# A change to a kernel

A Trainium2 kernel in raw Bass. Each change is traced through the code before it is run; then its result is given, and at the end why.

## The inputs

From the reference program:

~~~python
D_MODEL = 1024
BATCH = 1
SEQ = 256
DEPTH = 2
N_MIXERS = 2
N_A_LAYERS = (DEPTH + 1) // 2
N_B_LAYERS = DEPTH // 2
ATT_HEADS = 16
ATT_KV_HEADS = 4
HEAD_DIM = D_MODEL // ATT_HEADS
GROUP = ATT_HEADS // ATT_KV_HEADS
IDX_HEADS = 8
IDX_DIM = 64
TOPK_MAX = 256
Q_BLOCK = 128
ROPE_THETA = 10000.0
Q_COLS = ATT_HEADS * HEAD_DIM
KV_COLS = ATT_KV_HEADS * HEAD_DIM
IQ_COLS = IDX_HEADS * IDX_DIM
IK_COLS = IDX_DIM
IW_COLS = IDX_HEADS
IN_COLS = Q_COLS + 2 * KV_COLS + IQ_COLS + IK_COLS + IW_COLS
RWKV_HEAD = 64
RWKV_HEADS = D_MODEL // RWKV_HEAD
DECAY_LORA = 64
ICL_LORA = 64
GATE_LORA = 160
LNX_EPS = 64e-5
D_FF = 4 * D_MODEL
NORM_EPS = 1e-6
N_MIXERS_2 = 4
CONV_WIDTH = 3
CONV_DIM = D_MODEL
DIL_WINDOWS = (128, 512, 2048)
DIL_RATES = (1, 4, 16)
DIL_HEADS = 8
DIL_HEAD_DIM = D_MODEL // DIL_HEADS
DIL_DIM = DIL_HEADS * DIL_HEAD_DIM
SWA_HALF = 128
SWA_Q_HEADS = 16
SWA_KV_HEADS = 4
SWA_HEAD_DIM = 64
SWA_DIM = SWA_Q_HEADS * SWA_HEAD_DIM
DIFF_HEADS = 8
def setup_inputs(seed=0):
    out = dict(first_inputs(seed))
    for name, value in second_inputs(seed + 1).items():
        if name != "x":
            out[name + "_2"] = value
    return out
def setup_inputs(seed=0):
    import zlib
    import numpy as np
    out = dict(_drawn_inputs(seed))
    spreads = {}
    factors = {'rwkv_w1': 8.0,
     'rwkv_w2': 8.0,
     'rwkv_a0': 3.184,
     'rwkv_a1': 3.501,
     'rwkv_a2': 3.645,
     'rwkv_k_k': 4.519,
     'rwkv_k_a': 4.311,
     'rwkv_r_k': 3.441,
     'rwkv_lnx_w': 7.426,
     'rwkv_lnx_b': 7.47,
     'norm_g_2': 5.55,
     'final_g_2': 2.829}
    for name, (base, spread) in spreads.items():
        noise = np.random.default_rng([zlib.crc32(name.encode()), seed]).standard_normal(out[name].shape)
        drawn = base * np.exp(spread * noise) if base else spread * noise
        out[name] = __import__('jax').numpy.asarray(drawn.astype(out[name].dtype))
    for name, factor in factors.items():
        out[name] = (out[name] * factor).astype(out[name].dtype)
    return out
~~~

## The kernel

This version passes the check below. Parts that the changes do not touch are left out, as marked.

~~~python
from contextlib import ExitStack
import numpy as np
import concourse.bass as bass
from concourse import mybir
F32 = mybir.dt.float32
F32R = mybir.dt.float32r
BF16 = mybir.dt.bfloat16
ACT = mybir.ActivationFunctionType
ALU = mybir.AluOpType
AX = mybir.AxisListType
P = 128
SEQ = 256
TILES = SEQ // P
D = 1024
KT = D // P
# ... lines 16 to 41 left out
RN = 64
PAIRS = D // P
CHUNK = 64
CHUNKS = SEQ // CHUNK
DECAY_SCALE = -float(np.exp(-0.5))
LNX_EPS = 64e-5
LORA, GLORA = 64, 160
# ... lines 49 to 105 left out
def program(nc, A, out):
    parts, parts_bf = shape_constants()
    with ExitStack() as keep:
        def sem(name):
            return keep.enter_context(nc.semaphore(name))
# ... lines 111 to 128 left out
        X = sb("X", [P, TILES, D])
# ... lines 130 to 140 left out
        half_neg = sb("half_neg", [P, 2])
        less_k_a = sb("less_k_a", [P, KT])
        per_head = sb("per_head", [P, SEQ])
        view, at = {}, 0
# ... lines 145 to 148 left out
        at = 0
# ... lines 150 to 164 left out
        def xn_plan(t):
            t("xn_under", [P, 3 * KT * SEQ])
            return t("xn", [P, TILES, D])
        xn = scope(xn_plan)
        def mixer_plan(t):
            g2 = t("g2", [GHALF, 2, D])
            t("act_hi0_lo0_under", [P, 2 * KT * SEQ])
            return dict(g2=g2, vT=t("vT", [P, PAIRS, SEQ]), a=t("a", [P, PAIRS, SEQ]))
        mixer = scope(mixer_plan)
# ... lines 174 to 179 left out
        def dsa_plan(t):
            return dict(
# ... lines 182 to 190 left out
                rden=t("rden", [P, 2, GROUP]), o=t("o_dsa", [P, TILES, D]),
                w_idx=t("w_idx", [P, KT, 2 * HD + IDX_HEADS]),
            )
        def mlp_plan(t):
            return dict(relu=t("ff_relu", [P, 2, BLOCK]), sq=t("ff_sq", [P, 2, BLOCK]),
                        mod_w=t("mod_w", [P, 3, D]),
                        mod_all=t("mod_all", [P, 3 * D]),
                        hi=t("ff_hi", [P, 2, 4, SEQ], F32R), lo=t("ff_lo", [P, 2, 4, SEQ], F32R))
        def rwkv_plan(t):
            over = dict(rr=t("rr", [P, PAIRS, SEQ]), k=t("k_r", [P, PAIRS, SEQ]), bk=t("bk", [P, PAIRS, CHUNKS, 2, CHUNK]),
                        uv=t("uv", [P, PAIRS, CHUNKS, 2, RN]), gmid=t("gmid", [GHALF, 2, SEQ]), pc=t("pc", [P, PAIRS, CHUNKS]),
                        v_mean=t("v_mean", [P, PAIRS, CHUNKS]))
            flat = over["bk"][:, :, :, :, :].rearrange("p a c s t -> p (a c s t)")
            over["ka"] = flat[:, 2 * D:4 * D].rearrange("p (a t) -> p a t", t=SEQ)
            over["raw_kk"] = flat[:, 0:2 * D].rearrange("p (a t) -> p a t", t=SEQ)
            over["kk_square"] = over["ka"]
            free = over["uv"][:, :, :, :, :].rearrange("p a c s t -> p (a c s t)")
            over["f_w"], over["f_a"] = (free[:, 2 * D * n:2 * D * (n + 1)].rearrange("p (k t) -> p k t", t=SEQ) for n in range(2))
            over["y"], over["g"] = over["bk"][:, :, :, 0, :], over["bk"][:, :, :, 1, :]
            with ExitStack() as s:
                t2 = room(s)
                over.update(hT=t2("hT", [P, KT, SEQ + 1]), xx=t2("xx", [P, KT, SEQ]),
                            w1=t2("w1", [P, KT, LORA]), a1=t2("a1", [P, KT, LORA]), w2a2=t2("w2a2", [P, D]),
                            mid=t2("mid", [P, SEQ]), g1=t2("g1", [P, KT, GLORA]))
            for n in ("kk", "pinv", "cum", "sg"):
                over[n] = t(n, [P, PAIRS, SEQ])
            over["state"] = over["cum"][:, 0:4, :].rearrange("p a t -> p (a t)").rearrange("p (s a n) -> p s a n", s=2, a=PAIRS)
            return over
        def conv_plan(t):
            return dict(xin=t("xin", [P, 4, SEQ]), t=t("tpad", [P, 4, SEQ + 2]), cv=t("cv", [P, 4, SEQ]),
                        sz=t("sz", [P, 4, SEQ]), y=t("y_conv", [P, 4, SEQ]),
                        tmp=t("gated_conv", [P, 2, BLOCK]))
        def dil_plan(t):
            return dict(qk=t("qk", [P, 2 * DIL_GROUPS * DIL_HEADS, SEQ]), v=t("v_dil", [P, TILES, D]),
                        z=t("z_dil", [P, TILES, D]), xs=t("xs_d", [P, 2, BLOCK]), rot=t("rot_d", [P, 2, BLOCK]))
# ... lines 226 to 230 left out
        S = scope(dsa_plan)
        M = scope(mlp_plan)
        R = scope(rwkv_plan)
        MIXED = (act_f, R["f_w"], R["f_a"], R["rr"], act_f, act_f)
        less = mixer["vT"]
# ... lines 236 to 269 left out
        mod_full, mod_ready = sem("mod_full"), sem("mod_ready")
        up_relu, up_sq, mid_hi, mid_lo = sem("up_relu"), sem("up_sq"), sem("mid_hi"), sem("mid_lo")
# ... lines 272 to 278 stand in the diff
        k_early = sem("k_early")
        lora2_full, lora2_ready, ka_ready, k_ready = (sem(n) for n in ("lora2_full", "lora2_ready", "ka_ready", "k_ready"))
        cum_ready, cum_less, exp_step, decay_ready = (sem(n) for n in ("cum_ready", "cum_less", "exp_step", "decay_ready"))
        v_means, v_step, vT_full, vT_ready, v_centred = (sem(n) for n in ("v_means", "v_step", "vT_full", "vT_ready", "v_centred"))
        glora_full, glora_ready, gain_ready = sem("glora_full"), sem("glora_ready"), sem("gain_ready")
        less_ready = sem("less_k_a_ready")
        b_ready, b_late, operands, operands_late = sem("b_ready"), sem("b_late"), sem("scan_operands"), sem("scan_operands_late")
# ... lines 286 to 311 left out
        HALVES = (slice(0, BLOCK), slice(BLOCK, D))
# ... lines 313 to 318 left out
        def number(base, k, it, turn=8):
            return base + k if it is None else it * turn + (base + k)
        @block.sync
        def _(sp):
            def load(base, k, src, it=None, turn=8):
# ... lines 324 to 327 left out
                if len(src.shape) == 3:
                    dst = dst.rearrange("p (k n) -> p k n", k=src.shape[1])
                sp.dma_start(dst, src).then_inc(loaded[slot], 16)
# ... lines 331 to 392 left out
        def _(pool):
            def root(n, i):
                pool.wait_ge(sums_full, TILES * n + i + 1)
                pool.tensor_tensor(rstd[:, i:i + 1], total[:, i:i + 1], half_neg[:, i:i + 1], ALU.pow).then_inc(rstd_ready, 1)
# ... lines 397 to 399 left out
            def mid_root():
                pool.wait_ge(mid_total, 2)
                pool.tensor_tensor(mid_rstd, mid_sum, half_neg[:, :], ALU.pow).then_inc(mid_rooted, 1)
# ... lines 403 to 426 left out
            def load_lora():
                pool.wait_ge(x_updated, 4)
                pool.memset(R["hT"][:, :, 0:1], 0.0).then_inc(hT_edge, 1)
                for name in ("w1", "a1", "g1"):
                    pool.dma_start(R[name][:], A[f"rwkv_{name}"][0].rearrange("(k p) n -> p k n", p=P)).then_inc(lora_loaded, 16)
                for name, rows in (("w2", slice(0, LORA)), ("a2", slice(LORA, P))):
                    pool.dma_start(R["w2a2"][rows, :], A[f"rwkv_{name}"][0]).then_inc(lora_loaded, 16)
            def load_g2():
                pool.wait_ge(lora_full, 2)
                g2 = A["rwkv_g2"][0]
                pool.dma_start(mixer["g2"][:, :, :], g2.rearrange("(m p) n -> p m n", p=GHALF)).then_inc(g2_loaded, 16)
            halves = (slice(0, RN), slice(RN, P))
            def centre_values(half):
                at = slice(4 * half, 4 * half + 4)
                for h, rows in enumerate((slice(RN, P), slice(0, RN))):
                    v = R["uv"][rows, at, :, h, :].rearrange("p a c n -> p (a c) n")
                    mean = R["v_mean"][rows, at, :].rearrange("p a c -> p (a c)").unsqueeze(2).broadcast_to([RN, 4 * CHUNKS, RN])
                    pool.tensor_tensor(v, v, mean, ALU.add).then_inc(v_centred, 1)
                pool.wait_ge(v_centred, 2 * half + 2)
            def bonus_products(half):
                at = slice(4 * half, 4 * half + 4)
                for h, rows in enumerate(halves):
                    pool.tensor_tensor(R["k"][rows, at, :].rearrange("p a (c t) -> p (a c) t", t=CHUNK),
                                       R["rr"][rows, at, :].rearrange("p a (c t) -> p (a c) t", t=CHUNK),
                                       R["bk"][rows, at, :, 1 - h, :].rearrange("p a c t -> p (a c) t"), ALU.mult).then_inc(bonus_step, 1)
# ... lines 452 to 457 left out
            def late_operands():
                at = slice(4, 8)
                pool.tensor_tensor(R["kk"][:, at, :], R["kk"][:, at, :], R["sg"][:, at, :], ALU.mult)
                pool.tensor_tensor(R["rr"][:, at, :], R["rr"][:, at, :], R["cum"][:, at, :], ALU.mult).then_inc(late_step, 1)
                pool.wait_ge(late_step, 1)
                for h, rows in enumerate(halves):
                    for slot, src in ((h, mixer["a"]), (1 - h, R["k"])):
                        pool.tensor_tensor(R["bk"][rows, at, :, slot, :].rearrange("p a c t -> p (a c) t"),
                                                  src[rows, at, :].rearrange("p a (c t) -> p (a c) t", t=CHUNK),
                                           R["pinv"][rows, at, :].rearrange("p a (c t) -> p (a c) t", t=CHUNK), ALU.mult).then_inc(operands_late, 1)
# ... lines 468 to 475 stand in the diff
                pool.tensor_tensor(R["k"][:, at, :], R["k"][:, at, :], R["ka"][:, at, :], ALU.mult).then_inc(k_ready, 1)
# ... lines 477 to 483 stand in the diff
                weigh_bonus(0)
                pool.wait_ge(decay_ready, 2)
# ... lines 486 to 491 stand in the diff
                pool.wait_ge(glora_ready, 4)
                for pair in range(PAIRS):
                    gained = pool.tensor_scalar(mixer["a"][:, pair, :], glora[:, pair, :], LNX_W[:, pair:pair + 1], None, ALU.mult)
                gained.then_inc(gain_ready, 1)
                for b, u in ((0, 0), (2, 0), (1, 1), (3, 1)):
                    at = slice(2 * b, 2 * b + 2)
                    pool.wait_ge(bonus_taken, 2 * u + b // 2 + 1)
                    for pair in (2 * b, 2 * b + 1):
                        moved = pool.tensor_scalar(mixer["vT"][:, pair, :], mixer["vT"][:, pair, :], LNX_B[:, pair:pair + 1], None, ALU.add)
                    moved.then_inc(late_step, 1)
                    pool.wait_ge(late_step, 2 + 2 * u + b // 2)
                    pool.tensor_tensor(mixer["vT"][:, at, :], mixer["vT"][:, at, :], glora[:, at, :], ALU.mult).then_inc(offset_ready, 1)
                pool.wait_ge(gain_ready, 1)
                for c in range(CHUNKS):
# ... lines 506 to 510 left out
                    pool.tensor_tensor(R["pinv"][:, :, c * CHUNK:(c + 1) * CHUNK], R["y"][:, :, c, :],
                                       mixer["a"][:, :, c * CHUNK:(c + 1) * CHUNK], ALU.mult).then_inc(y_gained, 1)
# ... lines 513 to 516 left out
            pool.memset(half_neg[:, :], -0.5).then_inc(half_ready, 1)
# ... lines 518 to 531 left out
        def _(act):
# ... lines 533 to 547 left out
            def square(src, junk, to, sem_, count):
                act.wait_ge(sem_, count)
                act.activation(junk, src, ACT.Square, scale=D ** -0.5, accum_out=to).then_inc(squared, 1)
# ... lines 551 to 582 left out
            def late_loads():
# ... lines 584 to 587 left out
                for l in range(2):
                    act.dma_start(gate[:, l, :], A["b_mod_2"][l, 2 * D:3 * D].partition_broadcast(P)).then_inc(gate_loaded, 16)
# ... lines 590 to 712 left out
            def rwkv_in():
# ... lines 714 to 718 left out
                def leave(n):
                    act.wait_ge(granule_used, base + PER_BLOCK * (n + 1))
                    c, half = n // 2, n % 2
                    for j in range(2):
                        src = bank[2 * half + j][:, :]
                        if c < 2:
                            at = 4 * half + 2 * j
                            dst, src = R["k" if c == 0 else "rr"][:, at:at + 2, :], src.rearrange("p (k t) -> p k t", k=2)
                            act.activation(dst, src, ACT.Copy).then_inc(rkv_copied, 1)
# ... lines 728 to 740 left out
                for b in range(4):
                    act.wait_ge(turned, 4 * 3 + b + 1)
                    for kk in range(2):
                        kt = 2 * b + kk
                        moved = act.activation(R["hT"][:, kt, 1:SEQ + 1], bank[RKV_TURN[b]][:, kk * SEQ:(kk + 1) * SEQ], ACT.Copy, scale=MIXER[1][:, kt:kt + 1])
# ... lines 746 to 749 left out
                def splits(first, last):
                    for k in range(first, last):
                        split_hi(base, k)
                def keep_a(half):
                    act.wait_ge(less_ready, 1)
                    act.wait_ge(kk_sums, 1)
                    act.wait_ge(lora2_ready, 4 * half + 4)
                    for pair in range(4 * half, 4 * half + 4):
                        kept = act.activation(R["ka"][:, pair, :], mixer["a"][:, pair, :], ACT.Identity, bias=less_k_a[:, pair:pair + 1], scale=K_A[:, pair:pair + 1])
                    kept.then_inc(ka_ready, 1)
                def open_gates(half):
                    for pair in range(4 * half, 4 * half + 4):
                        act.wait_ge(lora2_full, 2 * (pair // 2) + 2)
                        src = slice(pair % 2 * SEQ, (pair % 2 + 1) * SEQ)
                        for j, (bias, dst) in enumerate(((W0, less), (A0, mixer["a"]))):
                            sg = act.activation(dst[:, pair, :], bank[4 + 2 * (pair % 4 // 2) + j][:, src], ACT.Sigmoid, bias=bias[:, pair:pair + 1])
                        sg.then_inc(lora2_ready, 1)
                splits(4, 8)
                leave(0)
                splits(8, 11)
                round_mix(1, (0, 1))
                splits(11, 12)
# ... lines 772 to 774 left out
                act.activation(R["mid"][0:LORA, :], bank[4][0:LORA, 0:SEQ], ACT.Tanh).then_inc(mid_ready, 1)
                act.activation(R["mid"][LORA:P, :], bank[4][LORA:P, 0:SEQ], ACT.Copy).then_inc(mid_ready, 1)
                splits(12, 13)
                round_mix(2, (0, 1))
                splits(13, 14)
                round_mix(2, (2, 3))
                splits(14, 16)
                leave(2)
                splits(16, 18)
                act.wait_ge(kk_made, 1)
                act.activation(R["kk_square"], R["raw_kk"], ACT.Square).then_inc(kk_squared, 1)
                splits(18, 20)
# ... lines 787 to 799 stand in the diff
                at = slice(4 * half, 4 * half + 4)
                act.wait_ge(cum_less, half + 1)
                act.activation(R["sg"][:, at, :], less[:, at, :], ACT.Exp, scale=DECAY_SCALE)
                act.activation(R["pinv"][:, at, :], R["cum"][:, at, :], ACT.Exp, scale=-DECAY_SCALE).then_inc(exp_step, 1)
                act.wait_ge(exp_step, 2 * half + 1)
                act.activation(R["cum"][:, at, :], R["cum"][:, at, :], ACT.Exp, scale=DECAY_SCALE).then_inc(exp_step, 1)
                act.wait_ge(exp_step, 2 * half + 2)
                act.activation(R["pc"][:, at, :], R["cum"][:, at, :].rearrange("p a (c t) -> p a c t", c=CHUNKS)[:, :, :, CHUNK - 1], ACT.Copy).then_inc(decay_ready, 1)
            def root(count):
                act.wait_ge(sums_ready, count)
                act.activation(per_head[:, :], per_head[:, :], ACT.Sqrt).then_inc(rw_root, 1)
            def rwkv_mid():
                for b in range(4):
                    act.wait_ge(glora_full, b + 1)
                    act.activation(glora[:, 2 * b:2 * b + 2, :], bank[b][:, :].rearrange("p (k t) -> p k t", k=2), ACT.Copy).then_inc(glora_ready, 1)
            def copy_values():
                for b in range(4):
                    act.wait_ge(vT_full, b + 1)
                    act.activation(mixer["vT"][:, 2 * b:2 * b + 2, :], bank[4 + b][:, :].rearrange("p (k t) -> p k t", k=2), ACT.Copy).then_inc(vT_ready, 1)
# ... lines 819 to 1012 left out
        def _(dve):
# ... lines 1014 to 1034 left out
            def scale_turned(n, b, dst, g, ready, shift=None, banks=(4, 5, 6, 7)):
                dve.wait_ge(turned, 4 * n + b + 1)
                for kk in range(2):
                    kt = 2 * b + kk
                    src = bank[banks[b]][:, kk * SEQ:(kk + 1) * SEQ]
# ... lines 1040 to 1081 left out
            def add_tile(name, n, i, l=None, tmp=None):
# ... lines 1083 to 1087 left out
                to, src = X[:, i, at], bank[2 * n + i][:, :]
                if l is not None:
# ... lines 1090 to 1092 left out
                    dve.tensor_tensor(tmp[:, i, :], src, gate[:, l, at], ALU.mult).then_inc(x_step, 1)
                    dve.wait_ge(x_step, step + 1)
                    src = tmp[:, i, :]
                dve.tensor_tensor(to, to, src, ALU.add).then_inc(x_updated, 1)
# ... lines 1097 to 1104 left out
            def dsa():
# ... lines 1106 to 1182 left out
                def output(u):
# ... lines 1184 to 1186 left out
                    dve.tensor_tensor(S["o"][:, i, n * SEQ:(n + 1) * SEQ].rearrange("p (c d) -> p c d", c=GROUP),
                                      bank[6 + slot][:, 0:GROUP * HD].rearrange("p (c d) -> p c d", c=GROUP),
                                      S["rden"][:, slot, :].unsqueeze(2).broadcast_to([P, GROUP, HD]), ALU.mult).then_inc(o_ready, 1)
# ... lines 1190 to 1282 left out
            def gate_rows(l, banks=(5, 3)):
                dve.wait_ge(gate_loaded, 32)
                for n, b in enumerate(banks):
# ... lines 1286 to 1291 stand in the diff
                dve.wait_ge(hT_edge, 1)
                def mix_part(pos, *parts):
# ... lines 1294 to 1304 left out
                def splits(first, last):
                    for k in range(first, last):
                        split_lo(base, k)
                def sum_decays(half):
                    at = slice(4 * half, 4 * half + 4)
                    for pair in range(4 * half, 4 * half + 4):
                        dve.wait_ge(lora2_ready, pair + 1)
                        sc = dve.tensor_tensor_scan(R["cum"][:, pair, :], view["keep"], less[:, pair, :], 0.0, ALU.mult, ALU.add)
                    sc.then_inc(cum_ready, 1)
                    dve.wait_ge(cum_ready, half + 1)
                    dve.tensor_tensor(less[:, at, :], R["cum"][:, at, :], less[:, at, :], ALU.subtract).then_inc(cum_less, 1)
# ... lines 1316 to 1327 left out
                splits(4, 6)
                mix_part(1, 0, 1)
                splits(6, 7)
                mix_part(1, 2, 3)
                splits(7, 8)
                mix_part(2, 0, 1, 2, 3)
                mix_part(3, 0, 1)
                splits(8, 9)
# ... lines 1336 to 1338 left out
                splits(9, 10)
                mix_part(3, 3)
                rest_part(1, 2, 3)
                splits(10, 11)
                dve.wait_ge(mix_lo, 4)
                mix_part(4, 0, 1)
                splits(11, 12)
                mix_part(4, 2, 3)
                splits(12, 13)
                rest_part(2, 0, 1, 2, 3)
                splits(13, 14)
                dve.wait_ge(rkv_copied, 4)
                dve.tensor_tensor(R["raw_kk"], R["k"][:, :, :], K_K.unsqueeze(2).broadcast_to([P, PAIRS, SEQ]), ALU.mult).then_inc(kk_made, 1)
                splits(14, 15)
                dve.wait_ge(mix_lo, 12)
                mix_part(5, 0, 1)
                splits(15, 16)
                mix_part(5, 2, 3)
# ... lines 1357 to 1369 stand in the diff
                at = slice(4 * half, 4 * half + 4)
                for h, rows in enumerate((slice(RN, P), slice(0, RN))):
                    dve.tensor_reduce(R["v_mean"][rows, at, :].rearrange("p a c -> p (a c)"),
                                      R["uv"][rows, at, :, h, :].rearrange("p a c n -> p (a c) n"), AX.X, ALU.add).then_inc(v_step, 1)
                dve.wait_ge(v_step, 2 * half + 2)
                dve.tensor_scalar(R["v_mean"][:, at, :], R["v_mean"][:, at, :], -1.0 / RN, None, ALU.mult).then_inc(v_means, 2)
# ... lines 1376 to 1394 stand in the diff
                def pairs_of(b):
# ... lines 1396 to 1417 stand in the diff
                    def done(u, name):
                        dve.wait_ge(sc_dve[u], at_dve(it, name))
# ... lines 1420 to 1423 left out
                    for u in range(2):
# ... lines 1425 to 1428 left out
                        dve.transpose(m.rearrange("p j t -> p (j t)"), n.rearrange("p j t -> p (j t)")).then_inc(sc_dve[u], 1)
                        for w in range(2):
# ... lines 1431 to 1436 stand in the diff
                        product(u, "keys")
                        dve.tensor_tensor(scan[u]["keys"][:, :, :], tiles(4 * u), all_tiles(key_mask), ALU.mult).then_inc(sc_dve[u], 1)
# ... lines 1439 to 1449 left out
                    if it == SCAN_TURNS - 1:
                        for u in range(2):
                            for half in range(2):
# ... lines 1453 to 1455 left out
                                dve.tensor_tensor(mixer["vT"][:, at, :], mixer["vT"][:, at, :], bank[4 * u + 2 + half][:, :].rearrange("p (k t) -> p k t", k=2), ALU.mult).then_inc(bonus_taken, 1)
# ... lines 1457 to 1467 left out
                    for u in range(2):
                        product(u, "solved")
                        pair = 4 * it + 2 * u + 1
                        for h, rows in enumerate(halves):
# ... lines 1472 to 1474 left out
                    for u in range(2):
# ... lines 1476 to 1478 left out
                        r = R["rr"][:, at, CHUNK:SEQ]
                        dve.tensor_tensor(r, r, bank[4 * u + 1][:, 0:6 * CHUNK].rearrange("p (a t) -> p a t", a=2), ALU.add).then_inc(sc_dve[u], 1)
                        product(u, "flow")
                        dve.tensor_tensor(R["kk"][:, at, CHUNK:3 * CHUNK].rearrange("p a (c t) -> p a c t", c=2),
                                          bank[4 * u + 2][:, 0:4 * CHUNK].rearrange("p (a c t) -> p a c t", a=2, c=2),
                                          unit.unsqueeze(1).unsqueeze(1).broadcast_to([P, 2, 2, RN]), ALU.add).then_inc(sc_dve[u], 1)
                        dve.tensor_tensor(R["g"][:, at, 0:3, :], bank[4 * u + 3][:, 0:6 * CHUNK].rearrange("p (a c t) -> p a c t", a=2, c=3),
                                          R["pc"][:, at, 0:3].unsqueeze(3).broadcast_to([P, 2, 3, RN]), ALU.mult).then_inc(sc_dve[u], 1)
            def rwkv_out():
# ... lines 1488 to 1497 left out
                for c in range(1, CHUNKS - 1):
                    dve.wait_ge(chain_full, c)
                    st = state[:, c - 1, :, :]
                    dve.tensor_tensor(st, rows(c - 1), R["pc"][:, :, c:c + 1].broadcast_to([P, PAIRS, RN]), ALU.mult).then_inc(chain_scaled, 1)
# ... lines 1502 to 1507 left out
                dve.wait_ge(var_full, 2)
                dve.tensor_scalar(per_head[:, :], bank[4][:, 0:SEQ], 1.0 / RN, LNX_EPS, ALU.mult, ALU.add).then_inc(sums_ready, 1)
# ... lines 1510 to 1516 stand in the diff
                    dve.wait_ge(mix_hi, 12 + b + 1)
                    dve.tensor_tensor(act_lo[0][at], act_f[at], act_hi[0][at].bitcast(F32), ALU.subtract).then_inc(mix_lo, 1)
                dve.wait_ge(y_gained, CHUNKS)
                for b in range(4):
                    at = slice(2 * b, 2 * b + 2)
                    dve.wait_ge(spread_full, 1)
                    dve.tensor_tensor(act_f[:, at, :], R["pinv"][:, at, :], bank[4 + b][:, :].rearrange("p (k t) -> p k t", k=2), ALU.mult).then_inc(out_step, 1)
                    dve.wait_ge(out_step, b + 1)
                    dve.tensor_tensor(act_f[:, at, :], act_f[:, at, :], mixer["vT"][:, at, :], ALU.add).then_inc(mixed, 1)
# ... lines 1526 to 1658 left out
                dve.wait_ge(rstd_ready, TILES * 4 + i + 1)
                for cols in HALVES:
                    dve.scalar_tensor_tensor(xn[:, i, cols], X[:, i, cols], rstd[:, i:i + 1], scale_row[:, cols], ALU.mult, ALU.mult).then_inc(out_ready, 1)
# ... lines 1662 to 1668 stand in the diff
            conv()
            dilated()
        @block.tensor
        def _(pe):
            def token_tile(i, slot, hi, lo, kts, n, dst, first, last):
                for kk, kt in enumerate(kts):
                    at = slice(kk * n, (kk + 1) * n)
                    x_hi, x_lo = hi[:, kt, i * P:(i + 1) * P], lo[:, kt, i * P:(i + 1) * P]
                    begin, end = first and kk == 0, last and kk == len(kts) - 1
# ... lines 1678 to 1686 left out
            def feature_granule(g, slot, hi, lo, q, banks, groups=range(4), inc=True):
                if inc:
                    pe.wait_ge(lo_ready, g + 1)
                for f in groups:
                    dst = banks[f // 2][:, (f % 2) * SEQ:(f % 2 + 1) * SEQ]
                    for kk in range(2):
                        kt = 2 * q + kk
                        at = slice(kk * BLOCK + f * P, kk * BLOCK + (f + 1) * P)
                        begin = q == 0 and kk == 0 and f % 2 == 0
                        end = q == PER_BLOCK - 1 and kk == 1
# ... lines 1697 to 1709 left out
            def turn(n, src):
                for i in range(TILES):
                    for b in range(4):
                        for kk in range(2):
                            kt = 2 * b + kk
                            mm = pe.transpose(bank[4 + b][:, (kk * TILES + i) * P:(kk * TILES + i + 1) * P],
                                              src[:, i, kt * P:(kt + 1) * P], ident)
# ... lines 1717 to 1934 left out
            def rwkv_in():
# ... lines 1936 to 1940 left out
                def lora_decay_and_rate():
                    pe.wait_ge(mod_ready, 4)
                    pe.wait_ge(mixed, 12)
                    for kt in range(KT):
                        for m, rows in enumerate((slice(0, LORA), slice(LORA, P))):
                            mm = pe.matmul(bank[4][rows, 0:SEQ], R[("w1", "a1")[m]][:, kt, :], MIXED[1 + m][:, kt, :],
# ... lines 1947 to 1956 left out
                def second_lora(half):
                    if half == 0:
                        pe.wait_ge(mid_ready, 2)
                    else:
                        pe.wait_ge(lora2_ready, 4)
                    for pair in range(4 * half, 4 * half + 4):
                        for j, rows in enumerate((slice(0, LORA), slice(LORA, P))):
                            mm = pe.matmul(bank[4 + 2 * (pair % 4 // 2) + j][:, pair % 2 * SEQ:(pair % 2 + 1) * SEQ], R["w2a2"][rows, pair * P:(pair + 1) * P],
                                           R["mid"][rows, :], start=True, stop=True)
                        mm.then_inc(lora2_full, 1)
                pe.wait_ge(lora_loaded, 16 * 5)
                for n in range(6):
# ... lines 1969 to 1974 left out
                    if n == 4:
                        pe.wait_ge(mid_ready, 3)
                        pe.wait_ge(sums_ready, 1)
                    for q in range(PER_BLOCK):
# ... lines 1979 to 1981 left out
                        if c < 2:
                            feature_granule(g, g % RING, hi, lo, q, banks)
# ... lines 1984 to 1989 stand in the diff
                        lora_gate()
                        pe.wait_ge(kk_squared, 1)
# ... lines 1992 to 1997 stand in the diff
                for par in range(2):
                    for g in range(4):
                        mm = pe.matmul(bank[b][32 * g:32 * g + 32, at], head_of[:, par, :], values[:, 2 * g + par, at], start=par == 0, stop=par == 1)
                return mm
            def spread(first):
                for par in range(2):
                    for g in range(4):
                        group = slice(32 * g, 32 * g + 32)
# ... lines 2006 to 2014 stand in the diff
                    for j in range(2):
                        at, dst = slice((2 * b + j) * P, (2 * b + j + 1) * P), bank[b][:, j * SEQ:(j + 1) * SEQ]
                        for m in range(2):
                            mm = pe.matmul(dst, mixer["g2"][:, m, at], R["gmid"][:, m, :], start=m == 0, stop=m == 1)
                    mm.then_inc(glora_full, 1)
            def turn_values():
                for b in range(4):
                    pe.wait_ge(kk_ready, b + 1)
                    for j in range(2):
                        for c in range(CHUNKS):
                            for h, rows in enumerate(halves):
                                values = halves[1 - h]
# ... lines 2027 to 2029 left out
            def scan_loop():
                tiles = [(p, c, h) for p in range(2) for c in range(CHUNKS) for h in range(2)]
                for it in range(SCAN_TURNS):
# ... lines 2033 to 2036 left out
                    def kk(u, p, c, h):
                        return R["kk"][halves[h], 4 * it + 2 * u + p, c * CHUNK:(c + 1) * CHUNK]
                    def bk(u, p, c, h, slot):
                        return R["bk"][halves[h], 4 * it + 2 * u + p, c, slot, :]
                    def tile(u, name, p, c, h):
                        return scan[u][name][halves[h], 4 * p + c, :]
                    def each(u, b, left, right):
                        for p, c, h in tiles:
                            at = (4 * p + c) * CHUNK
                            mm = pe.matmul(bank[4 * u + b][halves[h], at:at + CHUNK], left(u, p, c, h), right(u, p, c, h), start=True, stop=True)
# ... lines 2047 to 2053 left out
                    def B(u, p, c, h):
                        return bk(u, p, c, h, h)
                    for u in range(2):
                        if it == 0:
                            pe.wait_ge(operands, u + 1)
# ... lines 2059 to 2143 left out
                    for u in range(2):
                        def both(p, c, h):
                            return R["uv"][:, 4 * it + 2 * u + p, c, h, :]
                        def keys(p, c, h):
                            return scan[u]["tok"][:, 4 * p + c, h * RN:(h + 1) * RN]
                        def removed(p, c, h):
                            return scan[u]["keys"][halves[h], 4 * p + c, :]
                        def put(b, n, h, left, right):
                            return pe.matmul(bank[4 * u + b][halves[h], n * CHUNK:(n + 1) * CHUNK], left, right, start=True, stop=True)
# ... lines 2153 to 2163 left out
                        for p, c, h in tiles:
                            if c:
                                mm = put(1, 3 * p + c - 1, h, removed(p, c, h), scan[u]["reads"][halves[h], 4 * p + c, h, :])
                        mm.then_inc(sc_pe[u], 1)
                        for p, c, h in tiles:
                            if 1 <= c < CHUNKS - 1:
                                mm = put(2, 2 * p + c - 1, h, removed(p, c, h), keys(p, c, h)[halves[h], :])
                        mm.then_inc(sc_pe[u], 1)
            def rwkv_out():
                def chunk_products(b, left, right):
                    for pair in range(PAIRS):
                        for at in halves:
                            mm = pe.matmul(bank[b][at, pair * RN:(pair + 1) * RN], left(at, pair), right(at, pair), start=True, stop=True)
# ... lines 2177 to 2184 left out
                for c in range(1, CHUNKS):
                    if c > 1:
                        pe.wait_ge(chain_ready, c - 1)
                    if c < CHUNKS - 1:
                        chunk_products(c - 1, chunk(R["kk"], c), states(c)).then_inc(chain_full, 1)
                    if c > 2:
                        pe.wait_ge(y_ready, c - 2)
                    chunk_products(2 + c % 2, states(c), chunk(R["rr"], c)).then_inc(y_full, 1)
# ... lines 2193 to 2199 stand in the diff
                    for q in range(PER_BLOCK):
                        if n == 0:
                            pe.wait_ge(mix_lo, 12 + q + 1)
# ... lines 2203 to 2207 left out
            def conv():
# ... lines 2209 to 2212 left out
                for half in range(2):
                    for n, (left, count) in enumerate(((conv_x, 1), (conv_t, 1), (conv_b, 1), (conv_z, 2))):
# ... lines 2215 to 2320 left out
~~~

## The check

Each version is built for the chip and then run in the instruction-level simulator with its race detector on. The run must end, and the outputs must be finite and agree with the reference within bounds. A version can fail by a data race, a semaphore race, a deadlock, NaN or inf, wrong values, a read of memory that it has not written, or a refusal by the build. The simulator fills memory that was never written with NaN and refuses most reads of bytes that still belong to an earlier tile.

## Change 1, to the kernel above

~~~diff
--- before.py
+++ after.py
@@ -272,7 +272,6 @@
         ff_opened = sem("ff_opened")
         hT_edge, shifted, mixed, mix_hi, mix_lo = (sem(n) for n in ("hT_edge", "shifted", "mixed", "mix_hi", "mix_lo"))
         hT_ready, rkv_copied, lora_full, mid_ready = (sem(n) for n in ("hT_ready", "rkv_copied", "lora_full", "mid_ready"))
-        kk_inverse = sem("kk_inverse")
         kk_made, kk_squared, kk_sums, kk_spread, kk_ready = (sem(n) for n in ("kk_made", "kk_squared", "kk_sums", "kk_spread", "kk_ready"))
         sums_ready, rw_root, rw_inverse = sem("head_sums_ready"), sem("head_roots"), sem("head_inverses")
         square_step = sem("square_rstd_step")
@@ -468,8 +467,6 @@
             def rwkv():
                 at = slice(4, 8)
                 load_g2()
-                pool.wait_ge(sums_ready, 1)
-                pool.tensor_tensor(per_head[:, :], per_head[:, :], half_neg[:, 0:1].broadcast_to([P, SEQ]), ALU.pow).then_inc(kk_inverse, 1)
                 pool.wait_ge(operands, 2)
                 pool.wait_ge(ka_ready, 2)
                 pool.wait_ge(kk_made, 1)
@@ -477,7 +474,7 @@
                 pool.wait_ge(kk_ready, 4)
                 pool.tensor_tensor(mixer["a"][:, at, :], mixer["a"][:, at, :], R["kk"][:, at, :], ALU.mult).then_inc(b_late, 1)
                 pool.wait_ge(b_late, 1)
-                pool.wait_ge(v_means, 4)
+                pool.wait_ge(v_means, 2)
                 pool.wait_ge(vT_full, 4)
                 centre_values(0)
                 bonus_products(0)
@@ -486,6 +483,7 @@
                 pool.wait_ge(k_ready, 1)
                 late_operands()
                 pool.wait_ge(operands_late, 4)
+                pool.wait_ge(v_means, 4)
                 centre_values(1)
                 bonus_products(1)
                 weigh_bonus(1)
@@ -787,13 +785,15 @@
                 leave(3)
                 act.wait_ge(lora_full, 2)
                 act.activation(R["gmid"][:, :, :], bank[0][0:GHALF, :].rearrange("p (m t) -> p m t", m=2), ACT.Sigmoid).then_inc(mid_ready, 1)
+                root(1)
                 open_gates(0)
                 keep_a(0)
-                splits(20, 24)
+                splits(20, 21)
+                decays(0)
+                splits(21, 24)
                 leave(4)
                 open_gates(1)
                 keep_a(1)
-                decays(0)
                 leave(5)
                 decays(1)
             def decays(half):
@@ -1286,6 +1286,7 @@
                     dve.wait_ge(mod_full, 4 * l + 3 + n)
                     to = gate[:, l, n * BLOCK:(n + 1) * BLOCK]
                     dve.tensor_tensor(to, to, bank[b][:, :], ALU.add).then_inc(mod_ready, 1)
+            halves = (slice(0, RN), slice(RN, P))
             def rwkv_in():
                 base = STREAM["rkv"]
                 hT, xx = R["hT"], R["xx"]
@@ -1357,13 +1358,25 @@
                 splits(16, 20)
                 dve.wait_ge(kk_sums, 1)
                 dve.tensor_scalar(per_head[:, :], bank[1][:, 0:SEQ], 1e-24, None, ALU.max).then_inc(sums_ready, 1)
+                invert(1)
                 sum_decays(0)
-                splits(20, 22)
+                splits(20, 21)
+                for b in range(4):
+                    final_kk(b)
+                dve.wait_ge(kk_ready, 2)
+                at = slice(0, 4)
+                dve.tensor_tensor(mixer["a"][:, at, :], mixer["a"][:, at, :], R["kk"][:, at, :], ALU.mult).then_inc(b_ready, 1)
+                splits(21, 22)
                 dve.wait_ge(ka_ready, 1)
-                at = slice(0, 4)
                 dve.tensor_tensor(R["k"][:, at, :], R["k"][:, at, :], R["ka"][:, at, :], ALU.mult).then_inc(k_early, 1)
                 splits(22, 24)
+                dve.wait_ge(decay_ready, 1)
+                dve.wait_ge(b_ready, 1)
+                dve.wait_ge(k_early, 1)
+                dve.wait_ge(kk_ready, 4)
+                early_operands(0)
                 sum_decays(1)
+                early_operands(1)
                 means(0)
             def means(half):
                 dve.wait_ge(rkv_copied, 10 + 2 * half)
@@ -1376,19 +1389,19 @@
             def invert(n):
                 dve.wait_ge(rw_root, n)
                 dve.reciprocal(per_head[:, :], per_head[:, :]).then_inc(rw_inverse, 1)
-            halves = (slice(0, RN), slice(RN, P))
+            def early_operands(u):
+                at = slice(2 * u, 2 * u + 2)
+                for h, rows in enumerate(halves):
+                    for slot, src in ((h, mixer["a"]), (1 - h, R["k"])):
+                        dve.tensor_tensor(R["bk"][rows, at, :, slot, :].rearrange("p a c t -> p (a c) t"),
+                                          src[rows, at, :].rearrange("p a (c t) -> p (a c) t", t=CHUNK),
+                                          R["pinv"][rows, at, :].rearrange("p a (c t) -> p (a c) t", t=CHUNK), ALU.mult)
+                dve.tensor_tensor(R["kk"][:, at, :], R["kk"][:, at, :], R["sg"][:, at, :], ALU.mult)
+                dve.tensor_tensor(R["rr"][:, at, :], R["rr"][:, at, :], R["cum"][:, at, :], ALU.mult).then_inc(operands, 1)
             def final_kk(b):
                 at = slice(2 * b, 2 * b + 2)
                 dve.wait_ge(kk_spread, 1)
                 dve.tensor_tensor(R["kk"][:, at, :], R["raw_kk"][:, at, :], bank[4 + b][:, :].rearrange("p (k t) -> p k t", k=2), ALU.mult).then_inc(kk_ready, 1)
-            def rwkv_mid():
-                at = slice(0, 4)
-                final_kk(0)
-                final_kk(1)
-                dve.wait_ge(kk_ready, 2)
-                dve.tensor_tensor(mixer["a"][:, at, :], mixer["a"][:, at, :], R["kk"][:, at, :], ALU.mult).then_inc(b_ready, 1)
-                final_kk(2)
-                final_kk(3)
             def scan_loop():
                 def tiles(b, n=8):
                     return bank[b][:, 0:n * CHUNK].rearrange("p (j t) -> p j t", t=CHUNK)
@@ -1396,22 +1409,6 @@
                     return bank[b][:, :].rearrange("p (c s t) -> p c s t", c=CHUNKS, s=2)
                 def all_tiles(mask):
                     return mask.unsqueeze(1).broadcast_to([P, 8, CHUNK])
-                def early_operands(u):
-                    at = slice(2 * u, 2 * u + 2)
-                    for h, rows in enumerate(halves):
-                        for slot, src in ((h, mixer["a"]), (1 - h, R["k"])):
-                            dve.tensor_tensor(R["bk"][rows, at, :, slot, :].rearrange("p a c t -> p (a c) t"),
-                                              src[rows, at, :].rearrange("p a (c t) -> p (a c) t", t=CHUNK),
-                                              R["pinv"][rows, at, :].rearrange("p a (c t) -> p (a c) t", t=CHUNK), ALU.mult)
-                    dve.tensor_tensor(R["kk"][:, at, :], R["kk"][:, at, :], R["sg"][:, at, :], ALU.mult)
-                    dve.tensor_tensor(R["rr"][:, at, :], R["rr"][:, at, :], R["cum"][:, at, :], ALU.mult).then_inc(operands, 1)
-                dve.wait_ge(decay_ready, 1)
-                dve.wait_ge(b_ready, 1)
-                dve.wait_ge(k_early, 1)
-                dve.wait_ge(kk_ready, 4)
-                for u in range(2):
-                    early_operands(u)
-                means(1)
                 for it in range(SCAN_TURNS):
                     def product(u, name):
                         dve.wait_ge(sc_pe[u], at_pe(it, name))
@@ -1431,6 +1428,8 @@
                             cut = dve.tensor_tensor(scan[u]["cross"][:, w, :, :], tiles(4 * u), all_tiles(cross_mask[:, w, :]), ALU.mult)
                         cut.then_inc(sc_dve[u], 1)
                         dve.tensor_tensor(q, n, all_tiles(unit), ALU.add).then_inc(sc_dve[u], 1)
+                    if it == 0:
+                        means(1)
                     for u in range(2):
                         product(u, "square")
                         dve.transpose(scan[u]["m"][:, :, :].rearrange("p j t -> p (j t)"), bank[4 * u + 1][:, :]).then_inc(sc_dve[u], 1)
@@ -1510,7 +1509,7 @@
                 dve.wait_ge(offset_ready, 4)
                 dve.wait_ge(gain_ready, 1)
                 split_lo(STREAM["rwkv_out"], 2)
-                invert(1)
+                invert(2)
                 split_lo(STREAM["rwkv_out"], 3)
                 def rest_out(b):
                     at = (slice(None), slice(2 * b, 2 * b + 2), slice(None))
@@ -1662,7 +1661,6 @@
             dsa()
             mlp(0, "rkv")
             rwkv_in()
-            rwkv_mid()
             scan_loop()
             rwkv_out()
             mlp(1, "conv")
@@ -1984,6 +1982,10 @@
                         else:
                             token_granule(g, g % RING, hi, lo, (2 * q, 2 * q + 1), BLOCK, (banks[0][:, :], banks[1][:, :]),
                                           q == 0, q == PER_BLOCK - 1)
+                        if n == 4 and q == 1:
+                            pe.wait_ge(rw_inverse, 1)
+                            pe.wait_ge(lora2_ready, 4)
+                            spread(4).then_inc(kk_spread, 1)
                     if n == 1:
                         lora_decay_and_rate()
                     if n == 3:
@@ -1992,6 +1994,7 @@
                         head_sums(1, R["kk_square"]).then_inc(kk_sums, 1)
                         second_lora(0)
                     if n == 4:
+                        pe.wait_ge(kk_ready, 4)
                         second_lora(1)
             halves = (slice(0, RN), slice(RN, P))
             def head_sums(b, values, at=slice(0, SEQ)):
@@ -2006,9 +2009,6 @@
                         mm = pe.matmul(bank[first + g][:, par * SEQ:(par + 1) * SEQ], rows_of[group, par, :], per_head[group, :], start=True, stop=True)
                 return mm
             def rwkv_mid():
-                pe.wait_ge(kk_inverse, 1)
-                pe.wait_ge(lora2_ready, 8)
-                spread(4).then_inc(kk_spread, 1)
                 pe.wait_ge(g2_loaded, 16)
                 for b in range(4):
                     pe.wait_ge(rkv_copied, 10 + 2 * (b // 2))
@@ -2193,7 +2193,7 @@
                 for half in range(2):
                     pe.wait_ge(y_sq, 2 * half + 2)
                     head_sums(4, R["sg"], slice(half * P, (half + 1) * P)).then_inc(var_full, 1)
-                pe.wait_ge(rw_inverse, 1)
+                pe.wait_ge(rw_inverse, 2)
                 spread(4).then_inc(spread_full, 1)
                 pe.wait_ge(y_ready, CHUNKS - 1)
                 for n in range(2):
~~~

### Trace

1. The diff in order.
 - The semaphore `kk_inverse` is removed.
 - Pool `rwkv()`: the wait on `sums_ready` and the `pow` on `per_head` go. The first wait on `v_means` becomes 2, and a wait for 4 is put before `centre_values(1)`.
 - ACT: `root(1)` is added after the `gmid` sigmoid. `decays(0)` moves from after `keep_a(1)` to between `splits(20, 21)` and `splits(21, 24)`. It writes `sg`, `pinv`, `cum`, `pc`.
 - DVE: `halves` moves up. `rwkv_in` gains `invert(1)`, all four `final_kk`, the `b_ready` product, the early operands and their waits. `rwkv_mid` goes.
 - DVE scan: `early_operands` leaves it, and `means(1)` runs inside turn 0.
 - DVE and PE `rwkv_out`: the counts of `rw_root` and `rw_inverse` become 2.
 - PE: `spread(4)` moves to n == 4, q == 1. `second_lora(1)` gains a wait on `kk_ready` 4. The old waits in `rwkv_mid` go.

2. `kk_inverse` and the `pow`. The new path over `per_head` is: DVE `max` (`sums_ready` 1), ACT `Sqrt` (`rw_root` 1), DVE `reciprocal` (`rw_inverse` 1), PE `spread`. Each stage waits on the one before it. The same values result, since x^-0.5 equals 1/sqrt(x), and the floor 1e-24 keeps it finite. The later use counts 2 in `invert(2)` and in PE's wait. The ACT call of the later root is in a left-out line; `sums_ready` was already 2 there.

3. Does `invert(1)` deadlock? ACT reaches `root(1)` after `splits(18, 20)`, `leave(3)` and `lora_full` 2. PE granules 12 to 15 need low splits up to 16, and DVE did `splits(16, 20)` first. PE then does `lora_gate`, waits on `kk_squared` (set by ACT before `splits(18, 20)`) and does the head sums. Nothing there depends on DVE passing `invert(1)`. Closed.

4. PE at n == 4, q == 1. After granules 16 and 17 it waits on `rw_inverse` 1 and `lora2_ready` 4. The latter comes from `open_gates(0)`, which ACT runs right after `root(1)`. `spread(4)` writes banks 4 to 7. `second_lora(0)` had put pairs 0..3 into banks 4 + 2*(pair%4//2) + j, which are 4..7, and `open_gates(0)` has read all of them when the count is 4. The stream of n == 4 uses banks 0 and 1. `second_lora(1)` then overwrites banks 4..7 after `kk_ready` 4, so after all four `final_kk` reads. The banks are ordered.

5. `bk` aliases. `raw_kk` is flat 0..2048 and `ka` is flat 2048..4096. `early_operands(0)` writes pairs 0, 1 = flat 0..1024, and u = 1 writes 1024..2048. All `raw_kk` reads are done (`kk_ready` 4), and `ka` is untouched. `keep_a` waits on `kk_sums` before it overwrites `kk_square`. This closes.

6. The aliases of `kk`, `pinv`, `cum`, `sg`. These four are made after `with ExitStack() as s` has closed, so they take the room of `hT, xx, w1, a1, w2a2, mid, g1`. In fp32 elements per partition from the common start:
 - `hT` 8*257 = 2056: 0..2056
 - `xx` 2048: 2056..4104
 - `w1` 512: 4104..4616
 - `a1` 512: 4616..5128
 - `w2a2` 1024: 5128..6152
 - `mid` 256: 6152..6408
 - `g1` 8*160 = 1280: 6408..7688

 And `kk` 0..2048, `pinv` 2048..4096, `cum` 4096..6144, `sg` 6144..8192.

7. `final_kk` writes `kk` over `hT`. The printed DVE calls `mix_part(5, ...)` come earlier on the same queue, and PE's `spread` separates them by several waits. `sum_decays(0)` writes `cum` pairs 0..3 = 4096..5120, over `w1` and `a1` only. Those were read by the lora product at n == 1, whose results were copied before `second_lora(0)` could run. Not a fault.

8. Is the new place of `decays(0)` safe? It runs `act.activation(R["sg"][:, at, :], less[:, at, :], ACT.Exp, ...)` with at = 0..4, so it writes 6144..7168. That covers all of `mid` (6152..6408), the last 8 columns of `w2a2` (1016..1024, in pair 7's block) and part of `g1`. `g1` is finished, since ACT waited on `lora_full` 2. `mid` is still live: `second_lora(1)` reads `R["mid"][rows, :]` for pairs 4..7, and `R["w2a2"][rows, pair * P:(pair + 1) * P]` up to column 1024.

9. Does anything order those reads before the write? Before the change `decays(0)` followed `open_gates(1)`, which waits on `lora2_full` 6 and 8, so PE had read `mid`. Now ACT waits only for `cum_less` 1. That comes from `sum_decays(0)` and needs `lora2_ready` 1..4, the first half. `second_lora(1)` is issued by PE only after granules 16..19 and `kk_ready` 4. ACT does not wait for `lora2_full` 6 before the write; it does so only in the later `open_gates(1)`.

10. Is it ordered the other way, write before read? PE's read needs `kk_ready` 4. DVE signals that after `splits(20, 21)` and four `final_kk`, before it waits on `decay_ready`. Granules up to 19 need no split that stands after `decays(0)`. So no printed chain joins the ACT write and the PE read in either direction. The Trainium skill's architecture page says that engines are independent processors and meet only at semaphores, so this is an unsynchronised access to the same bytes. In the likely timing, the write lands first and `mid` holds exponentials, so the rates and decays of pairs 4..7 would also be wrong.

11. The rest. `v_means` rises by 2 per half, so waits of 2 and 4 match `means(0)` and `means(1)`. Pool's `late_operands` still needs `decay_ready` 2, which `decays(1)` gives. DVE's wait for `decay_ready` 1 is met, because `decays(0)` needs nothing beyond `cum_less` 1. The moved `early_operands` use `sg`, `cum` and `pinv` after that wait. `sum_decays(1)` writes `cum` 5120..6144 over `w2a2` only after `lora2_ready` 5, and later 6..8; the first scan, pair 4 at 5120..5376, touches `w2a2` columns below 512, which were read in the first half. Pair 5 reaches columns up to 504. Pairs 6 and 7 reach 504..1016, after `lora2_ready` 7, whose `lora2_full` 8 covers every read. No second fault.

12. Forecast: the semaphore counts balance and no cycle is found. The moved `decays(0)` writes `sg` over `mid` and the tail of `w2a2` while `second_lora(1)` has still to read them, with nothing between. The race detector should meet this before any comparison of values, as a data race between ACT and PE in SBUF.

Verdict before the run: it fails with a data race (chance of passing: 4 in 100).

### Result

The version failed with a data race.

~~~text
RaceCondition: Single-core race (core 0)
READ(mid) without proper synchronization with prior op WRITE(sg) which is Activation instruction #336, but this READ is only synchronized with Activation instructions through #335.
Prior Instruction I-1341 : ACT Activation wait:S[cum_less]>=1 out=[dt.float32@sg_set:[[2048, 128], [1, 1024]]] in=[dt.float32@vT_set:[[2048, 128], [1, 1024]], 0, -0.6065306597126334, 0] func=ActivationFunctionType.Exp 
Current Instruction I-5925 :  PE Matmult wait:S[lora2_ready]>=4 out=[dt.float32@bank4_set:[[512, 128], [1, 256]]] in=[dt.float32@mid_set:[[256, 64], [1, 256]], dt.float32@w2a2_set+512:[[1024, 64], [1, 128]]] start_tensor_calc=True stop_tensor_calc=True tile_size=(64, 128) tile_position=(0, 0) 
~~~

## Trying a fix

Steps 8 to 10 found this: ACT #336, the `Exp` writing `sg` after `cum_less` 1, is unordered with PE's 64-row read of `mid`; `w2a2_set+512` is pair 4. The repair supplies `lora2_full` 8, covering the last reads of `mid` and `w2a2`, before `decays(0)`.

~~~diff
--- before.py
+++ after.py
@@ -790,4 +790,5 @@
                 keep_a(0)
                 splits(20, 21)
+                act.wait_ge(lora2_full, 8)
                 decays(0)
                 splits(21, 24)
~~~

Count 8 is reached only after pair 7's matmuls, so both aliases are dead when `sg` is written. The new risk is a cycle. PE needs granules 16 to 19, `lora2_ready` 4 and `kk_ready` 4; DVE's `final_kk` needs high split 20. ACT supplies its share of all these before the new wait. High splits 21 to 23 are needed only afterwards. A left-out ring wait or a second hidden race is the remaining doubt. Chance of passing: 83 in 100.

The patched version passed the check.

The pass confirms that waiting for `lora2_full` 8 orders the `sg` write after PE's reads of `mid` and `w2a2`, without a cycle; it was not run on a chip. This cures the fault and keeps `decays(0)` ahead of `open_gates(1)`. It gives up overlap: the `pinv` and `cum` exponentials and `splits(21, 24)` now wait for the second half's matmuls too, although only the `sg` write conflicts.

## Why change 1 failed

The Trainium skill's architecture page states the deciding rule: engines meet only at semaphores, and unsynced access to the same memory is a real hazard. In the passing kernel `open_gates(1)` stood before `decays(0)`, and its waits on `lora2_full` 6 and 8 protected those reads. A chip could compute pairs 4..7 from overwritten `mid` (not run).

The trace in hindsight. Steps 8 and 9 decided it and hold. Step 7 is false in "over `w1` and `a1` only": `xx` is 2056..4104, so `cum` from 4096 also covers its last 8 elements. The printed `mix_part(5, ...)` calls stand earlier on the DVE queue, with DVE's wait on `kk_sums` 1 between them and that write; later uses of `xx` in left-out lines are not shown. Step 2 left the later ACT root to a left-out line. The failing run settles that the write and the read are unordered. The wrong values of step 10 were not run to an output. The patched version showed no second fault in the check.

To carry over. When a write moves earlier into a buffer that aliases the room of a closed scope, add up the offsets and find, for each buffer beneath it, the wait or explicit drain that covers its last use; here `open_gates(1)` had supplied that wait only by its place.
